# A change to a kernel

A Trainium2 kernel in Tile. Each change is traced through the code before it is run; then its result is given, and at the end why.

## The reference

~~~python
import numpy as np
def setup_inputs():
    num_nodes, num_edges, dim = 4096, 65536, 128
    src = np.random.randint(0, num_nodes, size=num_edges)
    dst = np.random.randint(0, num_nodes, size=num_edges)
    return {
        "node_features": np.random.randn(num_nodes, dim).astype(np.float32),
        "edge_index_src": src.astype(np.int32),
        "edge_index_dst": dst.astype(np.int32),
    }
def reference(node_features: np.ndarray, edge_index_src: np.ndarray,
              edge_index_dst: np.ndarray) -> np.ndarray:
    num_nodes, dim = node_features.shape
    output = np.zeros((num_nodes, dim), dtype=np.float32)
    for i in range(len(edge_index_src)):
        output[edge_index_dst[i]] += node_features[edge_index_src[i]]
    return output
import numpy as _np_drawn
_drawn = setup_inputs
def setup_inputs():
    _np_drawn.random.seed(219964988)
    return _drawn()
~~~

## The kernel

This version passes the check below.

~~~python
from contextlib import ExitStack
import concourse.bass as bass
import concourse.tile as tile
from concourse import bass_utils, mybir
from concourse._compat import with_exitstack
from concourse.masks import make_identity, make_lower_triangular
P = 128
F32 = mybir.dt.float32
BF16 = mybir.dt.bfloat16
I32 = mybir.dt.int32
U16 = mybir.dt.uint16
OP = mybir.AluOpType
AX = mybir.AxisListType
NB = 32
NCH = 24
NJ = 22
NQ = NCH // 4
GD = 8
CODE0 = 0x2000
@with_exitstack
def kernel_body(
    ctx: ExitStack,
    tc: tile.TileContext,
    node_features: bass.AP,
    edge_index_src: bass.AP,
    edge_index_dst: bass.AP,
    out: bass.AP,
):
    nc = tc.nc
    N, D = node_features.shape
    E = edge_index_src.shape[0]
    T = E // P
    src32 = edge_index_src.tensor.reshape([E]).bitcast(I32)
    dst32 = edge_index_dst.tensor.reshape([E]).bitcast(I32)
    cst = ctx.enter_context(tc.tile_pool(name="cst", bufs=1))
    flagp = ctx.enter_context(tc.tile_pool(name="flagp", bufs=1))
    fmax = flagp.tile([P, 8], F32, name="fmax")
    flag_i = flagp.tile([1, 1], I32, name="flag_i")
    ident = cst.tile([P, P], F32, name="ident")
    make_identity(nc, ident[:])
    with ExitStack() as fast:
        fast.enter_context(tc.manual_schedule())
        _fast(fast, tc, node_features, src32, dst32, out, cst, ident, fmax, flag_i, T)
    over = nc.values_load(flag_i[0:1, 0:1], min_val=0, max_val=1)
    with tc.If(over > 0):
        _general(tc, node_features, edge_index_src, edge_index_dst, out, ident)
def _fast(ctx, tc, X, src32, dst32, out, cst, ident, fmax, flag_i, T):
    nc = tc.nc
    V, S, G, PE = nc.vector, nc.scalar, nc.gpsimd, nc.tensor
    sb1 = ctx.enter_context(tc.tile_pool(name="sb1", bufs=1))
    sb2 = ctx.enter_context(tc.tile_pool(name="sb2", bufs=2))
    ps = ctx.enter_context(tc.tile_pool(name="ps", bufs=2, space=bass.MemoryType.PSUM))
    NT = NCH * NJ
    raw = sb1.tile([P, 7 * NT], I32, name="raw", tag="cum")
    rawd = raw[:, :2 * NT].rearrange("p (t w) -> p t w", w=2)
    raws = raw[:, 2 * NT:4 * NT].rearrange("p (t w) -> p t w", w=2)
    blk_i = raw[:, 4 * NT:5 * NT]
    code_i = raw[:, 5 * NT:6 * NT]
    sblk_i = raw[:, 6 * NT:]
    nc.sync.dma_start(out=rawd[:, :T, :], in_=bass.AP(dst32, 0, [[2 * T, P], [2, T], [1, 2]]))
    nc.scalar.dma_start(out=raws[:, :T, :], in_=bass.AP(src32, 0, [[2 * T, P], [2, T], [1, 2]]))
    V.memset(rawd[:, T:, :], 4096)
    V.memset(raws[:, T:, :], 0)
    identb = cst.tile([P, P], BF16, name="identb")
    V.tensor_copy(out=identb[:], in_=ident[:])
    before = cst.tile([P, P], BF16, name="before")
    G.memset(before[:], 1.0)
    G.affine_select(out=before[:], in_=before[:], pattern=[[1, P]], base=0,
                    channel_multiplier=-1, compare_op=OP.is_gt, fill=0.0)
    iota = cst.tile([P, P], U16, name="iota")
    G.iota(iota[:], pattern=[[1, P]], base=0, channel_multiplier=0)
    x3 = cst.tile([P, NB, 3, P], BF16, name="x3")
    d_lo = rawd[:, :, 0]
    s_lo = raws[:, :, 0]
    kd = sb1.tile([P, NCH * NJ], BF16, name="kd")
    kb = sb1.tile([P, NQ, NJ, 4], BF16, name="kb")
    ka = sb1.tile([P, NQ, NJ, 4], U16, name="ka")
    V.tensor_single_scalar(out=blk_i, in_=d_lo, scalar=7, op=OP.logical_shift_right)
    V.tensor_copy(out=kd[:], in_=blk_i)
    V.tensor_scalar(out=code_i, in0=s_lo, scalar1=127, scalar2=7,
                    op0=OP.bitwise_and, op1=OP.logical_shift_left)
    V.scalar_tensor_tensor(out=code_i, in0=d_lo, scalar=127, in1=code_i,
                           op0=OP.bitwise_and, op1=OP.bitwise_or)
    V.tensor_single_scalar(out=sblk_i, in_=s_lo, scalar=7, op=OP.logical_shift_right)
    def by_quad(t):
        return t.rearrange("p (j q l) -> p q j l", q=NQ, l=4)
    S.activation(out=kb[:], in_=by_quad(sblk_i), func=mybir.ActivationFunctionType.Copy, bias=1.0)
    S.activation(out=ka[:], in_=by_quad(code_i), func=mybir.ActivationFunctionType.Copy,
                 bias=float(CODE0))
    kab = ka[:].bitcast(BF16)
    JQ = NJ * NQ
    oh1 = sb1.tile([P, JQ, NB, 4], BF16, name="oh1", tag="oh")
    kdv = kd[:].rearrange("p (m l) -> p m l", l=4)
    psb = [ps.tile([P, 1024], F32, name=f"psb{h}", tag="psA") for h in range(2)]
    for b in range(NB):
        V.tensor_single_scalar(out=oh1[:, :, b, :], in_=kdv, scalar=float(b), op=OP.is_equal)
    for h in range(2):
        for j in range(NJ):
            PE.matmul(out=psb[h][:, :384], lhsT=before[:],
                      rhs=oh1[:, j * NQ:(j + 1) * NQ, 16 * h:16 * h + 16, :],
                      start=j == 0, stop=j == NJ - 1)
    v1 = {}
    def spread1(q):
        v1[q] = sb2.tile([P, NJ, 2, NB, 4], BF16, name="v1", tag="t1")
        ohq = oh1[:].rearrange("p (j q) b l -> p q j b l", q=NQ)[:, q]
        for k, key in ((0, kab), (1, kb[:])):
            V.tensor_tensor(out=v1[q][:, :, k], in0=ohq,
                            in1=key[:, q, :, None, :].to_broadcast([P, NJ, NB, 4]), op=OP.mult)
    spread1(0)
    cum1 = sb1.tile([P, NJ, NQ, NB, 4], BF16, name="cum1", tag="cum")
    oh1j = oh1[:].rearrange("p (j q) b l -> p j (q b l)", q=NQ)
    cum1j = cum1[:].rearrange("p j q b l -> p j (q b l)")
    for h in range(2):
        S.copy(out=cum1[:, 0, :, 16 * h:16 * h + 16, :],
               in_=psb[h][:, :384].rearrange("p (q b l) -> p q b l", q=NQ, b=16))
    for j in range(1, NJ):
        V.tensor_tensor(out=cum1j[:, j], in0=cum1j[:, j - 1], in1=oh1j[:, j - 1], op=OP.add)
    HJ = NJ // 2
    rank1 = sb1.tile([P, NQ, NJ, 4, 2], BF16, name="rank1")
    for h in range(2):
        js = slice(h * HJ, (h + 1) * HJ)
        V.tensor_tensor(out=cum1j[:, js], in0=cum1j[:, js], in1=oh1j[:, js], op=OP.mult)
        psr = ps.tile([P, 512], F32, name="psr", tag="misc")
        for b in range(NB):
            PE.matmul(out=psr[:, :HJ * NCH], lhsT=identb[:],
                      rhs=cum1[:, js, :, b, :].rearrange("p j q l -> p (j q) l"),
                      start=b == 0, stop=b == NB - 1)
        for k in range(2):
            S.copy(out=rank1[:, :, js, :, k],
                   in_=psr[:, :HJ * NCH].rearrange("p (j q l) -> p q j l", q=NQ, l=4))
    spread1(1)
    V.tensor_reduce(out=fmax[:, 0:1], in_=rank1[:].rearrange("p q j l k -> p (q j l k)"),
                    op=OP.max, axis=AX.X)
    sa = sb1.tile([P, NCH, NB], BF16, name="sa")
    sbk = sb1.tile([P, NCH, NB], BF16, name="sbk")
    def onehot(dst, keys2, n):
        V.tensor_tensor(
            out=dst.rearrange("p i (m k) -> p i m k", k=2),
            in0=iota[:, None, :].to_broadcast([P, n, P]).rearrange("p i (m k) -> p i m k", k=2),
            in1=keys2[:, :, None, :].to_broadcast([P, n, P // 2, 2]), op=OP.is_equal)
    for q in range(NQ):
        if q > 1:
            spread1(q)
        p1 = sb2.tile([P, NJ * 4, P], BF16, name="p1", tag="t2")
        onehot(p1[:], rank1[:, q].rearrange("p j l k -> p (j l) k"), NJ * 4)
        psm = ps.tile([P, 512], F32, name="psm", tag="misc")
        for l in range(4):
            js = [j for j in range(NJ) if j * NCH + q * 4 + l < T]
            for j in js:
                PE.matmul(out=psm[:, l * 64:(l + 1) * 64], lhsT=p1[:, j * 4 + l, :],
                          rhs=v1[q][:, j, :, :, l].rearrange("p k b -> p (k b)"),
                          start=j == js[0], stop=j == js[-1])
        pv = psm[:, :256].rearrange("p (l k b) -> p l k b", l=4, k=2)
        S.copy(out=sa[:, q * 4:q * 4 + 4, :], in_=pv[:, :, 0, :])
        S.copy(out=sbk[:, q * 4:q * 4 + 4, :], in_=pv[:, :, 1, :])
    for i in range(0, NB, 8):
        xf = sb2.tile([P, 8, P], F32, name="xf")
        nc.sync.dma_start(out=xf[:], in_=X[i * P:(i + 8) * P, :].rearrange("(s p) f -> p s f", p=P))
        for v in range(3):
            S.copy(out=x3[:, i:i + 8, v, :], in_=xf[:])
            if v < 2:
                V.tensor_tensor(out=xf[:], in0=xf[:], in1=x3[:, i:i + 8, v, :], op=OP.subtract)
    state = {}
    def pass2(g):
        d0 = g * GD
        ov2 = sb1.tile([P, 2, NCH, NB, GD], BF16, name="ov2", tag="oh")
        oh2, v2 = ov2[:, 0], ov2[:, 1]
        for s in range(NB):
            V.tensor_single_scalar(out=oh2[:, :, s, :], in_=sbk[:, :, d0:d0 + GD],
                                   scalar=float(s + 1), op=OP.is_equal)
        psb2 = ps.tile([P, 512], F32, name="psb2", tag="misc")
        for c in range(NCH):
            PE.matmul(out=psb2[:, :NB * GD], lhsT=before[:], rhs=oh2[:, c],
                      start=c == 0, stop=c == NCH - 1)
        cum2 = sb1.tile([P, NCH, NB, GD], BF16, name="cum2", tag="cum")
        S.copy(out=cum2[:, 0], in_=psb2[:, :NB * GD].rearrange("p (s d) -> p s d", s=NB))
        yield
        V.tensor_tensor(out=v2, in0=oh2,
                        in1=sa[:, :, None, d0:d0 + GD].to_broadcast([P, NCH, NB, GD]), op=OP.mult)
        yield
        for c in range(1, NCH):
            V.tensor_tensor(out=cum2[:, c], in0=cum2[:, c - 1], in1=oh2[:, c - 1], op=OP.add)
        V.tensor_tensor(out=cum2[:], in0=cum2[:], in1=oh2, op=OP.mult)
        psr = ps.tile([P, 512], F32, name="psr2", tag="misc")
        for s in range(NB):
            PE.matmul(out=psr[:, :NCH * GD], lhsT=identb[:], rhs=cum2[:, :, s, :],
                      start=s == 0, stop=s == NB - 1)
        rank2 = sb2.tile([P, GD, NCH, 2], BF16, name="rank2")
        for k in range(2):
            S.copy(out=rank2[:, :, :, k],
                   in_=psr[:, :NCH * GD].rearrange("p (c d) -> p d c", d=GD))
        yield
        V.tensor_reduce(out=fmax[:, 1 + g:2 + g], in_=rank2[:].rearrange("p d c k -> p (d c k)"),
                        op=OP.max, axis=AX.X)
        ps2 = None
        pa = sb2.tile([P, GD, NB], BF16, name="pa")
        slo2 = sb2.tile([P, GD, NB, 2], U16, name="slo2")
        dlo2 = sb2.tile([P, GD, NB, 2], U16, name="dlo2")
        for half in range(2):
            ps2 = ps.tile([P, 512], F32, name="ps2", tag="misc")
            for d in range(half * 4, half * 4 + 4):
                p2 = sb2.tile([P, NCH, P], BF16, name="p2")
                onehot(p2[:], rank2[:, d], NCH)
                for c in range(NCH):
                    PE.matmul(out=ps2[:, (d % 4) * NB:(d % 4 + 1) * NB], lhsT=p2[:, c, :],
                              rhs=v2[:, c, :, d], start=c == 0, stop=c == NCH - 1)
            hs = slice(half * 4, half * 4 + 4)
            S.copy(out=pa[:, hs], in_=ps2[:, :4 * NB].rearrange("p (d s) -> p d s", d=4))
            if half == 0:
                yield
        pau = pa[:].bitcast(U16).rearrange("p d s -> p (d s)")[:, :, None].to_broadcast(
            [P, GD * NB, 2])
        V.tensor_scalar(out=slo2[:].rearrange("p d s k -> p (d s) k"), in0=pau, scalar1=7,
                        scalar2=None, op0=OP.logical_shift_right)
        V.tensor_single_scalar(out=dlo2[:].rearrange("p d s k -> p (d s) k"), in_=pau,
                               scalar=127, op=OP.bitwise_and)
        state[g] = (slo2, dlo2)
        yield
    iotas = cst.tile([P, P], U16, name="iotas")
    G.iota(iotas[:], pattern=[[1, P]], base=CODE0 >> 7, channel_multiplier=0)
    def onehots(d):
        g, dd = divmod(d, GD)
        slo2, dlo2 = state[g]
        oh = sb2.tile([P, 2, NB, P], BF16, name="oh", tag="t2")
        ohs, ohd = oh[:, 0], oh[:, 1]
        for dst, io, keys in ((ohs, iotas, slo2), (ohd, iota, dlo2)):
            V.tensor_tensor(
                out=dst.rearrange("p i (m k) -> p i m k", k=2),
                in0=io[:, None, :].to_broadcast([P, NB, P]).rearrange("p i (m k) -> p i m k", k=2),
                in1=keys[:, dd, :, None, :].to_broadcast([P, NB, P // 2, 2]), op=OP.is_equal)
        return ohs, ohd
    def blocks(k, oh, a):
        psa = ps.tile([P, 1024], F32, name="psa", tag="psA")
        for i in range(8):
            s = k * 8 + i
            PE.matmul(out=psa[:, i * P:(i + 1) * P], lhsT=oh[0][:, s, :], rhs=oh[1][:, s, :],
                      start=True, stop=True)
        S.copy(out=a[:, k * 8:k * 8 + 8, :], in_=psa[:].rearrange("p (s m) -> p s m", s=8))
    def product(k, a, pso):
        for s in range(k * 8, k * 8 + 8):
            for v in range(3):
                PE.matmul(out=pso[:, :P], lhsT=a[:, s, :], rhs=x3[:, s, v, :],
                          start=s == 0 and v == 0, stop=s == NB - 1 and v == 2)
    def finish(d, pso):
        res = sb2.tile([P, P], F32, name="res")
        S.copy(out=res[:], in_=pso[:, :P])
        nc.sync.dma_start(out=out[d * P:(d + 1) * P, :], in_=res[:])
    for _ in pass2(0):
        pass
    gen = None
    prev = None
    for d in range(NB):
        if d % GD == 0:
            for _ in gen or ():
                pass
            gen = pass2(d // GD + 1) if d // GD + 1 < NB // GD else None
        oh = onehots(d)
        if gen is not None:
            next(gen, None)
        a = sb2.tile([P, NB, P], BF16, name="a", tag="t1")
        pso = ps.tile([P, 512], F32, name="pso", tag="pso")
        for k in range(4):
            blocks(k, oh, a)
            if prev is not None:
                product(k, prev[1], prev[2])
        if prev is not None:
            finish(prev[0], prev[2])
        prev = (d, a, pso)
    for k in range(4):
        product(k, prev[1], prev[2])
    finish(prev[0], prev[2])
    fall = cst.tile([P, 1], F32, name="fall")
    V.tensor_reduce(out=fall[:], in_=fmax[:, :1 + NB // GD], op=OP.max, axis=AX.X)
    psf = ps.tile([P, 512], F32, name="psf", tag="misc")
    PE.transpose(out=psf[:1, :P], in_=fall[:], identity=ident[:])
    fone = cst.tile([1, 1], F32, name="fone")
    V.tensor_reduce(out=fone[:], in_=psf[:1, :P], op=OP.max, axis=AX.X)
    V.tensor_single_scalar(out=flag_i[:], in_=fone[:], scalar=127.5, op=OP.is_gt)
def _general(tc, X, edge_src, edge_dst, out, ident):
    nc = tc.nc
    N, D = X.shape
    E = edge_src.shape[0]
    with ExitStack() as ctx:
        sb = ctx.enter_context(tc.tile_pool(name="gsb", bufs=1))
        ps = ctx.enter_context(tc.tile_pool(name="gps", bufs=1, space=bass.MemoryType.PSUM))
        strictL = sb.tile([P, P], F32, name="strictL")
        make_lower_triangular(nc, strictL[:], val=1.0, diag=False)
        zt = sb.tile([P, D], F32, name="zt")
        nc.vector.memset(zt[:], 0.0)
        for i in range(N // P):
            nc.gpsimd.dma_start(out=out[i * P:(i + 1) * P, :], in_=zt[:])
        idx = []
        for name, e in (("src", edge_src), ("dst", edge_dst)):
            h = e.tensor.reshape([E]).bitcast(I32)
            idx.append(bass.AP(h, 0, [[2 * P, E // P], [2, P], [1, 1]]))
        with tc.For_i(0, E // P, 1) as j:
            src_col = sb.tile([P, 1], I32, name="src_col")
            dst_col = sb.tile([P, 1], I32, name="dst_col")
            nc.gpsimd.dma_start(out=src_col[:], in_=idx[0][bass.ds(j, 1)].rearrange("o p w -> (o p) w"))
            nc.gpsimd.dma_start(out=dst_col[:], in_=idx[1][bass.ds(j, 1)].rearrange("o p w -> (o p) w"))
            rows = sb.tile([P, D], F32, name="rows")
            nc.gpsimd.indirect_dma_start(
                out=rows[:], out_offset=None, in_=X[:, :],
                in_offset=bass.IndirectOffsetOnAxis(ap=src_col[:, :1], axis=0))
            dst_f = sb.tile([P, 1], F32, name="dst_f")
            nc.vector.tensor_copy(out=dst_f[:], in_=dst_col[:])
            dst_t = ps.tile([P, P], F32, name="dst_t")
            nc.tensor.transpose(out=dst_t[:], in_=dst_f[:].to_broadcast([P, P]), identity=ident[:])
            dst_row = sb.tile([P, P], F32, name="dst_row")
            nc.vector.tensor_copy(out=dst_row[:], in_=dst_t[:])
            same = sb.tile([P, P], F32, name="same")
            nc.vector.tensor_tensor(out=same[:], in0=dst_f[:].to_broadcast([P, P]),
                                    in1=dst_row[:], op=OP.is_equal)
            earlier = sb.tile([P, P], F32, name="earlier")
            nc.vector.tensor_tensor(out=earlier[:], in0=same[:], in1=strictL[:], op=OP.mult)
            cnt = sb.tile([P, 1], F32, name="cnt")
            nc.vector.tensor_reduce(out=cnt[:], in_=earlier[:], op=OP.add, axis=AX.X)
            first = sb.tile([P, 1], F32, name="first")
            nc.vector.tensor_single_scalar(out=first[:], in_=cnt[:], scalar=0.0, op=OP.is_equal)
            sums = ps.tile([P, D], F32, name="sums")
            nc.tensor.matmul(out=sums[:], lhsT=same[:], rhs=rows[:], start=True, stop=True)
            m = sb.tile([P, D], F32, name="m")
            nc.vector.tensor_copy(out=m[:], in_=sums[:])
            use_f = sb.tile([P, 1], F32, name="use_f")
            nc.vector.tensor_scalar(out=use_f[:], in0=dst_f[:], scalar1=float(-N), scalar2=None,
                                    op0=OP.add)
            nc.vector.tensor_scalar(out=use_f[:], in0=use_f[:], scalar1=first[:, :1],
                                    scalar2=float(N), op0=OP.mult, op1=OP.add)
            use = sb.tile([P, 1], I32, name="use")
            nc.vector.tensor_copy(out=use[:], in_=use_f[:])
            nc.gpsimd.indirect_dma_start(
                out=out[:, :], out_offset=bass.IndirectOffsetOnAxis(ap=use[:, :1], axis=0),
                in_=m[:], in_offset=None, compute_op=OP.add, bounds_check=N - 1,
                oob_is_err=False)
_INS = ['node_features', 'edge_index_src', 'edge_index_dst']
_OUTS = [((4096, 128), 'float32')]
def kernel(**inputs):
    import numpy as _np
    import concourse.bacc as _bacc
    import concourse.tile as _tile
    from concourse import mybir as _mybir
    from concourse.bass_utils import run_bass_kernel_spmd as _run
    nc = _bacc.Bacc("TRN2", target_bir_lowering=False, num_devices=1)
    arrays, args = {}, []
    for name in _INS:
        a = _np.ascontiguousarray(inputs[name])
        if a.dtype.kind in "iu":
            a = a.astype(_np.int64)
        arrays[f"in_{name}_dram"] = a
        args.append(nc.dram_tensor(f"in_{name}_dram", a.shape, _mybir.dt.from_np(a.dtype), kind="ExternalInput").ap())
    for i, (shape, dtype) in enumerate(_OUTS):
        dt = _mybir.dt.from_np(_np.dtype(dtype))
        args.append(nc.dram_tensor(f"out_{i}_dram", shape, dt, kind="ExternalOutput").ap())
    with _tile.TileContext(nc) as tc:
        kernel_body(tc, *args)
    r = _run(nc, [arrays], core_ids=[0])
    got = tuple(r.results[0][f"out_{i}_dram"] for i in range(len(_OUTS)))
    return got[0]
~~~

## The check

Each version is built for the chip and then run in the instruction-level simulator with its race detector on. The run must end, and the outputs must be finite and agree with the reference within bounds. A version can fail by a data race, a semaphore race, a deadlock, NaN or inf, wrong values, a read of memory that it has not written, or a refusal by the build. The simulator fills memory that was never written with NaN and refuses most reads of bytes that still belong to an earlier tile. Tile gives a tile its slot at its first write; tiles of one tag take their slots in the order in which the code first writes them, while other ready work may be reordered; a deadlock over slots is found when the kernel is built.

## Change 1, to the kernel above

~~~diff
--- before.py
+++ after.py
@@ -14,9 +14,13 @@
 NB = 32
 NCH = 24
 NJ = 22
+NH = NCH // 2
 NQ = NCH // 4
-GD = 8
+QH = NQ // 2
 CODE0 = 0x2000
+KG = 10
+GROUPS = (6, 8, 8)
+GE = 2
 @with_exitstack
 def kernel_body(
     ctx: ExitStack,
@@ -34,24 +38,28 @@
     dst32 = edge_index_dst.tensor.reshape([E]).bitcast(I32)
     cst = ctx.enter_context(tc.tile_pool(name="cst", bufs=1))
     flagp = ctx.enter_context(tc.tile_pool(name="flagp", bufs=1))
+    dram = ctx.enter_context(tc.tile_pool(name="dram", bufs=1, space=bass.MemoryType.DRAM))
     fmax = flagp.tile([P, 8], F32, name="fmax")
     flag_i = flagp.tile([1, 1], I32, name="flag_i")
+    x3d = dram.tile([N, 3 * P], BF16, name="x3d")
     ident = cst.tile([P, P], F32, name="ident")
     make_identity(nc, ident[:])
     with ExitStack() as fast:
         fast.enter_context(tc.manual_schedule())
-        _fast(fast, tc, node_features, src32, dst32, out, cst, ident, fmax, flag_i, T)
+        _fast(fast, tc, node_features, src32, dst32, out, ident, fmax, flag_i, x3d, T)
     over = nc.values_load(flag_i[0:1, 0:1], min_val=0, max_val=1)
     with tc.If(over > 0):
         _general(tc, node_features, edge_index_src, edge_index_dst, out, ident)
-def _fast(ctx, tc, X, src32, dst32, out, cst, ident, fmax, flag_i, T):
+def _fast(ctx, tc, X, src32, dst32, out, ident, fmax, flag_i, x3d, T):
     nc = tc.nc
     V, S, G, PE = nc.vector, nc.scalar, nc.gpsimd, nc.tensor
+    COPY = mybir.ActivationFunctionType.Copy
     sb1 = ctx.enter_context(tc.tile_pool(name="sb1", bufs=1))
     sb2 = ctx.enter_context(tc.tile_pool(name="sb2", bufs=2))
+    xg = ctx.enter_context(tc.tile_pool(name="xg", bufs=6))
     ps = ctx.enter_context(tc.tile_pool(name="ps", bufs=2, space=bass.MemoryType.PSUM))
     NT = NCH * NJ
-    raw = sb1.tile([P, 7 * NT], I32, name="raw", tag="cum")
+    raw = sb1.tile([P, 7 * NT], I32, name="raw", tag="c1")
     rawd = raw[:, :2 * NT].rearrange("p (t w) -> p t w", w=2)
     raws = raw[:, 2 * NT:4 * NT].rearrange("p (t w) -> p t w", w=2)
     blk_i = raw[:, 4 * NT:5 * NT]
@@ -61,22 +69,50 @@
     nc.scalar.dma_start(out=raws[:, :T, :], in_=bass.AP(src32, 0, [[2 * T, P], [2, T], [1, 2]]))
     V.memset(rawd[:, T:, :], 4096)
     V.memset(raws[:, T:, :], 0)
-    identb = cst.tile([P, P], BF16, name="identb")
+    NX = 4
+    BX = NB // NX
+    xf = []
+    for i in range(NX):
+        xf.append(xg.tile([P, BX, P], F32, name="xf", tag="xg"))
+        nc.sync.dma_start(out=xf[i][:], in_=X[i * BX * P:(i + 1) * BX * P, :].rearrange(
+            "(s p) f -> p s f", p=P))
+    identb = sb1.tile([P, P], BF16, name="identb")
+    before = sb1.tile([P, P], BF16, name="before")
+    ones = sb1.tile([P, P], BF16, name="ones")
+    upto = sb1.tile([P, P], BF16, name="upto")
+    iota = sb1.tile([P, P], U16, name="iota")
+    iotas = sb1.tile([P, P], U16, name="iotas")
     V.tensor_copy(out=identb[:], in_=ident[:])
-    before = cst.tile([P, P], BF16, name="before")
-    G.memset(before[:], 1.0)
-    G.affine_select(out=before[:], in_=before[:], pattern=[[1, P]], base=0,
+    G.memset(ones[:], 1.0)
+    G.affine_select(out=before[:], in_=ones[:], pattern=[[1, P]], base=0,
                     channel_multiplier=-1, compare_op=OP.is_gt, fill=0.0)
-    iota = cst.tile([P, P], U16, name="iota")
+    G.affine_select(out=upto[:], in_=ones[:], pattern=[[-1, P]], base=0,
+                    channel_multiplier=1, compare_op=OP.is_ge, fill=0.0)
     G.iota(iota[:], pattern=[[1, P]], base=0, channel_multiplier=0)
-    x3 = cst.tile([P, NB, 3, P], BF16, name="x3")
+    G.iota(iotas[:], pattern=[[1, P]], base=CODE0 >> 7, channel_multiplier=0)
+    p2b = [sb1.tile([P, NCH, P], BF16, name=f"p2b{i}") for i in range(2)]
+    for t in p2b:
+        G.memset(t[:, :NH, 64:], 0.0)
+        G.memset(t[:, NH:, :64], 0.0)
     d_lo = rawd[:, :, 0]
     s_lo = raws[:, :, 0]
-    kd = sb1.tile([P, NCH * NJ], BF16, name="kd")
+    kdh = [sb1.tile([P, NJ, NH], BF16, name=f"kd{h}") for h in range(2)]
     kb = sb1.tile([P, NQ, NJ, 4], BF16, name="kb")
     ka = sb1.tile([P, NQ, NJ, 4], U16, name="ka")
     V.tensor_single_scalar(out=blk_i, in_=d_lo, scalar=7, op=OP.logical_shift_right)
-    V.tensor_copy(out=kd[:], in_=blk_i)
+    for h in range(2):
+        V.tensor_copy(out=kdh[h][:], in_=blk_i.rearrange("p (j c) -> p j c", c=NCH)[
+            :, :, h * NH:(h + 1) * NH])
+    oh1 = [sb1.tile([P, NJ, QH, NB, 4], BF16, name=f"oh1{h}", tag=f"o{h}") for h in range(2)]
+    cum1 = [None, None]
+    def oh1s(h):
+        for b in range(NB):
+            V.tensor_single_scalar(
+                out=oh1[h][:].rearrange("p j q b l -> p (j q) b l")[:, :, b, :],
+                in_=kdh[h][:].rearrange("p j (q l) -> p (j q) l", l=4),
+                scalar=float(b), op=OP.is_equal)
+    oh1s(0)
+    oh1s(1)
     V.tensor_scalar(out=code_i, in0=s_lo, scalar1=127, scalar2=7,
                     op0=OP.bitwise_and, op1=OP.logical_shift_left)
     V.scalar_tensor_tensor(out=code_i, in0=d_lo, scalar=127, in1=code_i,
@@ -84,151 +120,232 @@
     V.tensor_single_scalar(out=sblk_i, in_=s_lo, scalar=7, op=OP.logical_shift_right)
     def by_quad(t):
         return t.rearrange("p (j q l) -> p q j l", q=NQ, l=4)
-    S.activation(out=kb[:], in_=by_quad(sblk_i), func=mybir.ActivationFunctionType.Copy, bias=1.0)
-    S.activation(out=ka[:], in_=by_quad(code_i), func=mybir.ActivationFunctionType.Copy,
-                 bias=float(CODE0))
+    x3 = sb1.tile([P, NB, 3, P], BF16, name="x3")
+    def x_part(i, v):
+        S.copy(out=x3[:, i * BX:(i + 1) * BX, v, :], in_=xf[i][:])
+        if v < 2:
+            G.tensor_tensor(out=xf[i][:], in0=xf[i][:], in1=x3[:, i * BX:(i + 1) * BX, v, :],
+                            op=OP.subtract)
+        else:
+            nc.sync.dma_start(
+                out=x3d[i * BX * P:(i + 1) * BX * P, :].rearrange("(s p) w -> p s w", p=P),
+                in_=x3[:, i * BX:(i + 1) * BX, :, :].rearrange("p s v f -> p s (v f)"))
+    for i in range(NX):
+        x_part(i, 0)
+    later = {(0, 3): (0, 1), (0, 7): (1, 1), (0, 11): (2, 1), (0, 15): (3, 1),
+             (0, 19): (0, 2), (1, 1): (1, 2), (1, 5): (2, 2), (1, 9): (3, 2)}
+    def counts(h):
+        cum1[h] = sb1.tile([P, NJ, QH, NB, 4], BF16, name=f"cum1{h}", tag=f"c{h}")
+        flat = [t[h][:].rearrange("p j q b l -> p j (q b l)") for t in (cum1, oh1)]
+        for j in range(NJ):
+            if j % 2 == 0:
+                psc = ps.tile([P, 1024], F32, name="psc", tag="psA")
+            o = psc[:, (j % 2) * 512:(j % 2) * 512 + 384]
+            todo = [(before, flat[1][:, j])]
+            if j >= 1:
+                todo.append((ones, flat[1][:, j - 1]))
+            if j >= 2:
+                todo += [(upto, flat[1][:, j - 2]), (identb, flat[0][:, j - 2])]
+            for i, (w, rhs) in enumerate(todo):
+                PE.matmul(out=o, lhsT=w[:], rhs=rhs, start=i == 0, stop=i == len(todo) - 1)
+            S.copy(out=flat[0][:, j], in_=o)
+            if (h, j) == (0, 0):
+                S.activation(out=kb[:], in_=by_quad(sblk_i), func=COPY, bias=1.0)
+                S.activation(out=ka[:], in_=by_quad(code_i), func=COPY, bias=float(CODE0))
+            if (h, j) in later:
+                x_part(*later[h, j])
+    counts(0)
     kab = ka[:].bitcast(BF16)
-    JQ = NJ * NQ
-    oh1 = sb1.tile([P, JQ, NB, 4], BF16, name="oh1", tag="oh")
-    kdv = kd[:].rearrange("p (m l) -> p m l", l=4)
-    psb = [ps.tile([P, 1024], F32, name=f"psb{h}", tag="psA") for h in range(2)]
-    for b in range(NB):
-        V.tensor_single_scalar(out=oh1[:, :, b, :], in_=kdv, scalar=float(b), op=OP.is_equal)
-    for h in range(2):
-        for j in range(NJ):
-            PE.matmul(out=psb[h][:, :384], lhsT=before[:],
-                      rhs=oh1[:, j * NQ:(j + 1) * NQ, 16 * h:16 * h + 16, :],
-                      start=j == 0, stop=j == NJ - 1)
     v1 = {}
     def spread1(q):
         v1[q] = sb2.tile([P, NJ, 2, NB, 4], BF16, name="v1", tag="t1")
-        ohq = oh1[:].rearrange("p (j q) b l -> p q j b l", q=NQ)[:, q]
         for k, key in ((0, kab), (1, kb[:])):
-            V.tensor_tensor(out=v1[q][:, :, k], in0=ohq,
+            V.tensor_tensor(out=v1[q][:, :, k], in0=oh1[q // QH][:, :, q % QH],
                             in1=key[:, q, :, None, :].to_broadcast([P, NJ, NB, 4]), op=OP.mult)
-    spread1(0)
-    cum1 = sb1.tile([P, NJ, NQ, NB, 4], BF16, name="cum1", tag="cum")
-    oh1j = oh1[:].rearrange("p (j q) b l -> p j (q b l)", q=NQ)
-    cum1j = cum1[:].rearrange("p j q b l -> p j (q b l)")
-    for h in range(2):
-        S.copy(out=cum1[:, 0, :, 16 * h:16 * h + 16, :],
-               in_=psb[h][:, :384].rearrange("p (q b l) -> p q b l", q=NQ, b=16))
-    for j in range(1, NJ):
-        V.tensor_tensor(out=cum1j[:, j], in0=cum1j[:, j - 1], in1=oh1j[:, j - 1], op=OP.add)
+    rank1 = [sb1.tile([P, QH, 4, NJ, 2], BF16, name=f"rank1{h}") for h in range(2)]
     HJ = NJ // 2
-    rank1 = sb1.tile([P, NQ, NJ, 4, 2], BF16, name="rank1")
-    for h in range(2):
-        js = slice(h * HJ, (h + 1) * HJ)
-        V.tensor_tensor(out=cum1j[:, js], in0=cum1j[:, js], in1=oh1j[:, js], op=OP.mult)
-        psr = ps.tile([P, 512], F32, name="psr", tag="misc")
-        for b in range(NB):
-            PE.matmul(out=psr[:, :HJ * NCH], lhsT=identb[:],
-                      rhs=cum1[:, js, :, b, :].rearrange("p j q l -> p (j q) l"),
-                      start=b == 0, stop=b == NB - 1)
-        for k in range(2):
-            S.copy(out=rank1[:, :, js, :, k],
-                   in_=psr[:, :HJ * NCH].rearrange("p (j q l) -> p q j l", q=NQ, l=4))
-    spread1(1)
-    V.tensor_reduce(out=fmax[:, 0:1], in_=rank1[:].rearrange("p q j l k -> p (q j l k)"),
-                    op=OP.max, axis=AX.X)
+    def ranks(h):
+        for i in range(2):
+            js = slice(i * HJ, (i + 1) * HJ)
+            V.tensor_tensor(out=cum1[h][:, js], in0=cum1[h][:, js], in1=oh1[h][:, js], op=OP.mult)
+            psr = ps.tile([P, 512], F32, name="psr", tag="misc")
+            for b in range(NB):
+                PE.matmul(out=psr[:, :HJ * NH], lhsT=identb[:],
+                          rhs=cum1[h][:, js, :, b, :].rearrange("p j q l -> p (j q) l"),
+                          start=b == 0, stop=b == NB - 1)
+            for k in range(2):
+                S.copy(out=rank1[h][:, :, :, js, k],
+                       in_=psr[:, :HJ * NH].rearrange("p (j q l) -> p q l j", q=QH, l=4))
     sa = sb1.tile([P, NCH, NB], BF16, name="sa")
     sbk = sb1.tile([P, NCH, NB], BF16, name="sbk")
-    def onehot(dst, keys2, n):
+    def onehot(dst, keys2, n, m=P, io=None):
+        io = (io or iota)[:, None, :m].to_broadcast([P, n, m])
         V.tensor_tensor(
             out=dst.rearrange("p i (m k) -> p i m k", k=2),
-            in0=iota[:, None, :].to_broadcast([P, n, P]).rearrange("p i (m k) -> p i m k", k=2),
-            in1=keys2[:, :, None, :].to_broadcast([P, n, P // 2, 2]), op=OP.is_equal)
-    for q in range(NQ):
-        if q > 1:
-            spread1(q)
-        p1 = sb2.tile([P, NJ * 4, P], BF16, name="p1", tag="t2")
-        onehot(p1[:], rank1[:, q].rearrange("p j l k -> p (j l) k"), NJ * 4)
+            in0=io.rearrange("p i (m k) -> p i m k", k=2),
+            in1=keys2[:, :, None, :].to_broadcast([P, n, m // 2, 2]), op=OP.is_equal)
+    def move1(q):
         psm = ps.tile([P, 512], F32, name="psm", tag="misc")
         for l in range(4):
+            if l % 2 == 0:
+                p1 = sb2.tile([P, 2, NJ, P], BF16, name="p1", tag="t2")
+            onehot(p1[:, l % 2], rank1[q // QH][:, q % QH, l], NJ)
             js = [j for j in range(NJ) if j * NCH + q * 4 + l < T]
             for j in js:
-                PE.matmul(out=psm[:, l * 64:(l + 1) * 64], lhsT=p1[:, j * 4 + l, :],
+                PE.matmul(out=psm[:, l * 64:(l + 1) * 64], lhsT=p1[:, l % 2, j, :],
                           rhs=v1[q][:, j, :, :, l].rearrange("p k b -> p (k b)"),
                           start=j == js[0], stop=j == js[-1])
         pv = psm[:, :256].rearrange("p (l k b) -> p l k b", l=4, k=2)
         S.copy(out=sa[:, q * 4:q * 4 + 4, :], in_=pv[:, :, 0, :])
         S.copy(out=sbk[:, q * 4:q * 4 + 4, :], in_=pv[:, :, 1, :])
-    for i in range(0, NB, 8):
-        xf = sb2.tile([P, 8, P], F32, name="xf")
-        nc.sync.dma_start(out=xf[:], in_=X[i * P:(i + 8) * P, :].rearrange("(s p) f -> p s f", p=P))
-        for v in range(3):
-            S.copy(out=x3[:, i:i + 8, v, :], in_=xf[:])
-            if v < 2:
-                V.tensor_tensor(out=xf[:], in0=xf[:], in1=x3[:, i:i + 8, v, :], op=OP.subtract)
-    state = {}
+    gidx = sb1.tile([P, NCH, KG], I32, name="gidx")
+    gkey = sb1.tile([P, NCH, KG, 2], U16, name="gkey")
+    gt1 = sb1.tile([P, 4, KG], I32, name="gt1")
+    gt2 = sb1.tile([P, 4, KG], U16, name="gt2")
+    gt3 = sb1.tile([P, 4, KG], F32, name="gt3")
+    def gather_keys(q):
+        cs = slice(q * 4, q * 4 + 4)
+        code = sa[:, cs, :KG].bitcast(U16)
+        V.tensor_single_scalar(out=gt2[:], in_=code, scalar=7, op=OP.logical_shift_right)
+        V.tensor_copy(out=gt1[:], in_=gt2[:])
+        V.scalar_tensor_tensor(out=gt3[:], in0=sbk[:, cs, :KG], scalar=128.0, in1=gt1[:],
+                               op0=OP.mult, op1=OP.add)
+        V.tensor_scalar(out=gidx[:, cs, :], in0=gt3[:], scalar1=-float(P + (CODE0 >> 7)),
+                        scalar2=0.0, op0=OP.add, op1=OP.max)
+        V.tensor_scalar(out=gt3[:], in0=sbk[:, cs, :KG], scalar1=0.5, scalar2=128.0,
+                        op0=OP.is_lt, op1=OP.mult)
+        V.tensor_single_scalar(out=gt2[:], in_=code, scalar=127, op=OP.bitwise_and)
+        for k in range(2):
+            V.tensor_tensor(out=gkey[:, cs, :, k], in0=gt3[:], in1=gt2[:], op=OP.add)
+    rows = {}
+    def gather(d, q):
+        t = xg.tile([P, 4, 3 * P], BF16, name="rows", tag="xg")
+        for l in range(4):
+            G.indirect_dma_start(
+                out=t[:, l, :], out_offset=None, in_=x3d[:, :],
+                in_offset=bass.IndirectOffsetOnAxis(ap=gidx[:, q * 4 + l, d:d + 1], axis=0))
+        rows[d, q] = t
+    psg = {}
+    def gather_sum(d, q):
+        oh = sb2.tile([P, 4, P], BF16, name="ohg", bufs=6)
+        onehot(oh[:], gkey[:, q * 4:q * 4 + 4, d, :], 4)
+        if q == 0:
+            psg[d] = ps.tile([P, 512], F32, name="psg", tag=f"pso{d % 2 if d < GE else 1}", bufs=1)
+        t = rows.pop((d, q))
+        for l in range(4):
+            PE.matmul(out=psg[d][:, :3 * P], lhsT=oh[:, l, :], rhs=t[:, l, :],
+                      start=q == 0 and l == 0, stop=q == NQ - 1 and l == 3)
+        if q == NQ - 1:
+            finish(d, psg.pop(d))
+    def finish(d, pso):
+        res = sb2.tile([P, P], F32, name="res")
+        V.tensor_reduce(out=res[:], in_=pso[:, :3 * P].rearrange("p (v f) -> p f v", v=3),
+                        op=OP.add, axis=AX.X)
+        nc.sync.dma_start(out=out[d * P:(d + 1) * P, :], in_=res[:])
+    order = [(d, q) for q in range(NQ) for d in range(GE)]
+    order += [(d, q) for d in range(GE, KG) for q in range(NQ)]
+    issued, summed = 0, 0
+    def issue(n):
+        nonlocal issued
+        while issued < min(n, len(order)):
+            gather(*order[issued])
+            issued += 1
+    def add_up(n):
+        nonlocal summed
+        while summed < min(n, len(order)):
+            issue(summed + 6)
+            gather_sum(*order[summed])
+            summed += 1
+    spread1(0)
+    ranks(0)
+    counts(1)
+    for q in range(NQ):
+        if q == QH:
+            ranks(1)
+        move1(q)
+        if q + 1 < NQ:
+            spread1(q + 1)
+        else:
+            for h in range(2):
+                V.tensor_reduce(out=fmax[:, h:h + 1],
+                                in_=rank1[h][:].rearrange("p q l j k -> p (q l j k)"),
+                                op=OP.max, axis=AX.X)
+        gather_keys(q)
+        for d in range(GE):
+            if issued < 6:
+                issue(issued + 1)
+        if q >= 1:
+            add_up(GE * q)
+    first = [KG + sum(GROUPS[:g]) for g in range(len(GROUPS))]
+    keys2 = {}
     def pass2(g):
-        d0 = g * GD
-        ov2 = sb1.tile([P, 2, NCH, NB, GD], BF16, name="ov2", tag="oh")
-        oh2, v2 = ov2[:, 0], ov2[:, 1]
+        d0, gd = first[g], GROUPS[g]
+        oh2 = sb1.tile([P, NCH, NB, gd], BF16, name="oh2", tag="o0")
+        v2 = sb1.tile([P, NCH, NB, gd], BF16, name="v2", tag="o1")
         for s in range(NB):
-            V.tensor_single_scalar(out=oh2[:, :, s, :], in_=sbk[:, :, d0:d0 + GD],
+            V.tensor_single_scalar(out=oh2[:, :, s, :], in_=sbk[:, :, d0:d0 + gd],
                                    scalar=float(s + 1), op=OP.is_equal)
-        psb2 = ps.tile([P, 512], F32, name="psb2", tag="misc")
-        for c in range(NCH):
-            PE.matmul(out=psb2[:, :NB * GD], lhsT=before[:], rhs=oh2[:, c],
-                      start=c == 0, stop=c == NCH - 1)
-        cum2 = sb1.tile([P, NCH, NB, GD], BF16, name="cum2", tag="cum")
-        S.copy(out=cum2[:, 0], in_=psb2[:, :NB * GD].rearrange("p (s d) -> p s d", s=NB))
-        yield
-        V.tensor_tensor(out=v2, in0=oh2,
-                        in1=sa[:, :, None, d0:d0 + GD].to_broadcast([P, NCH, NB, GD]), op=OP.mult)
-        yield
-        for c in range(1, NCH):
-            V.tensor_tensor(out=cum2[:, c], in0=cum2[:, c - 1], in1=oh2[:, c - 1], op=OP.add)
-        V.tensor_tensor(out=cum2[:], in0=cum2[:], in1=oh2, op=OP.mult)
+        yield
+        W = NB * gd
+        psb = ps.tile([P, 512], F32, name="psb", tag="misc")
+        for h in range(2):
+            for c in range(NH):
+                PE.matmul(out=psb[:, h * W:(h + 1) * W], lhsT=before[:], rhs=oh2[:, h * NH + c],
+                          start=c == 0, stop=c == NH - 1)
+        cum2 = sb1.tile([P, NCH, NB, gd], BF16, name="cum2", tag="c0")
+        for h in range(2):
+            S.copy(out=cum2[:, h * NH],
+                   in_=psb[:, h * W:(h + 1) * W].rearrange("p (s d) -> p s d", s=NB))
+        V.tensor_tensor(out=v2[:], in0=oh2[:],
+                        in1=sa[:, :, None, d0:d0 + gd].to_broadcast([P, NCH, NB, gd]), op=OP.mult)
+        yield
+        cums = cum2[:].rearrange("p (h c) s d -> p h c s d", h=2)
+        ohs2 = oh2[:].rearrange("p (h c) s d -> p h c s d", h=2)
+        for c in range(1, NH):
+            V.tensor_tensor(out=cums[:, :, c], in0=cums[:, :, c - 1], in1=ohs2[:, :, c - 1],
+                            op=OP.add)
+        yield
+        V.tensor_tensor(out=cum2[:], in0=cum2[:], in1=oh2[:], op=OP.mult)
+        yield
         psr = ps.tile([P, 512], F32, name="psr2", tag="misc")
         for s in range(NB):
-            PE.matmul(out=psr[:, :NCH * GD], lhsT=identb[:], rhs=cum2[:, :, s, :],
+            PE.matmul(out=psr[:, :NCH * gd], lhsT=identb[:], rhs=cum2[:, :, s, :],
                       start=s == 0, stop=s == NB - 1)
-        rank2 = sb2.tile([P, GD, NCH, 2], BF16, name="rank2")
+        rank2 = sb2.tile([P, gd, NCH, 2], BF16, name="rank2")
         for k in range(2):
             S.copy(out=rank2[:, :, :, k],
-                   in_=psr[:, :NCH * GD].rearrange("p (c d) -> p d c", d=GD))
-        yield
-        V.tensor_reduce(out=fmax[:, 1 + g:2 + g], in_=rank2[:].rearrange("p d c k -> p (d c k)"),
+                   in_=psr[:, :NCH * gd].rearrange("p (c d) -> p d c", d=gd))
+        ps2 = ps.tile([P, 512], F32, name="ps2", tag="misc")
+        for d in range(gd):
+            p2 = p2b[d % 2]
+            for h in range(2):
+                cs = slice(h * NH, (h + 1) * NH)
+                onehot(p2[:, cs, h * 64:h * 64 + 64], rank2[:, d, cs], NH, 64)
+            for c in range(NCH):
+                PE.matmul(out=ps2[:, d * NB:(d + 1) * NB], lhsT=p2[:, c, :],
+                          rhs=v2[:, c, :, d], start=c == 0, stop=c == NCH - 1)
+            if d % 3 == 2 and d < gd - 1:
+                yield
+        V.tensor_reduce(out=fmax[:, 2 + g:3 + g], in_=rank2[:].rearrange("p d c k -> p (d c k)"),
                         op=OP.max, axis=AX.X)
-        ps2 = None
-        pa = sb2.tile([P, GD, NB], BF16, name="pa")
-        slo2 = sb2.tile([P, GD, NB, 2], U16, name="slo2")
-        dlo2 = sb2.tile([P, GD, NB, 2], U16, name="dlo2")
-        for half in range(2):
-            ps2 = ps.tile([P, 512], F32, name="ps2", tag="misc")
-            for d in range(half * 4, half * 4 + 4):
-                p2 = sb2.tile([P, NCH, P], BF16, name="p2")
-                onehot(p2[:], rank2[:, d], NCH)
-                for c in range(NCH):
-                    PE.matmul(out=ps2[:, (d % 4) * NB:(d % 4 + 1) * NB], lhsT=p2[:, c, :],
-                              rhs=v2[:, c, :, d], start=c == 0, stop=c == NCH - 1)
-            hs = slice(half * 4, half * 4 + 4)
-            S.copy(out=pa[:, hs], in_=ps2[:, :4 * NB].rearrange("p (d s) -> p d s", d=4))
-            if half == 0:
-                yield
+        yield
+        pa = sb2.tile([P, gd, NB], BF16, name="pa")
+        S.copy(out=pa[:], in_=ps2[:, :W].rearrange("p (d s) -> p d s", d=gd))
         pau = pa[:].bitcast(U16).rearrange("p d s -> p (d s)")[:, :, None].to_broadcast(
-            [P, GD * NB, 2])
+            [P, W, 2])
+        slo2 = sb2.tile([P, gd, NB, 2], U16, name="slo2")
+        dlo2 = sb2.tile([P, gd, NB, 2], U16, name="dlo2")
         V.tensor_scalar(out=slo2[:].rearrange("p d s k -> p (d s) k"), in0=pau, scalar1=7,
                         scalar2=None, op0=OP.logical_shift_right)
         V.tensor_single_scalar(out=dlo2[:].rearrange("p d s k -> p (d s) k"), in_=pau,
                                scalar=127, op=OP.bitwise_and)
-        state[g] = (slo2, dlo2)
-        yield
-    iotas = cst.tile([P, P], U16, name="iotas")
-    G.iota(iotas[:], pattern=[[1, P]], base=CODE0 >> 7, channel_multiplier=0)
-    def onehots(d):
-        g, dd = divmod(d, GD)
-        slo2, dlo2 = state[g]
+        keys2[g] = (slo2, dlo2)
+        yield
+    def onehots(g, i):
         oh = sb2.tile([P, 2, NB, P], BF16, name="oh", tag="t2")
-        ohs, ohd = oh[:, 0], oh[:, 1]
-        for dst, io, keys in ((ohs, iotas, slo2), (ohd, iota, dlo2)):
-            V.tensor_tensor(
-                out=dst.rearrange("p i (m k) -> p i m k", k=2),
-                in0=io[:, None, :].to_broadcast([P, NB, P]).rearrange("p i (m k) -> p i m k", k=2),
-                in1=keys[:, dd, :, None, :].to_broadcast([P, NB, P // 2, 2]), op=OP.is_equal)
-        return ohs, ohd
+        for k, io in ((0, iotas), (1, iota)):
+            onehot(oh[:, k], keys2[g][k][:, i], NB, io=io)
+        return oh[:, 0], oh[:, 1]
     def blocks(k, oh, a):
         psa = ps.tile([P, 1024], F32, name="psa", tag="psA")
         for i in range(8):
@@ -238,44 +355,47 @@
         S.copy(out=a[:, k * 8:k * 8 + 8, :], in_=psa[:].rearrange("p (s m) -> p s m", s=8))
     def product(k, a, pso):
         for s in range(k * 8, k * 8 + 8):
-            for v in range(3):
-                PE.matmul(out=pso[:, :P], lhsT=a[:, s, :], rhs=x3[:, s, v, :],
-                          start=s == 0 and v == 0, stop=s == NB - 1 and v == 2)
-    def finish(d, pso):
-        res = sb2.tile([P, P], F32, name="res")
-        S.copy(out=res[:], in_=pso[:, :P])
-        nc.sync.dma_start(out=out[d * P:(d + 1) * P, :], in_=res[:])
-    for _ in pass2(0):
-        pass
-    gen = None
+            PE.matmul(out=pso[:, :3 * P], lhsT=a[:, s, :],
+                      rhs=x3[:, s, :, :].rearrange("p v f -> p (v f)"),
+                      start=s == 0, stop=s == NB - 1)
+    STEPS = 8
+    for i, _ in enumerate(pass2(0)):
+        add_up(GE * NQ + i // 2)
+    n0 = summed
     prev = None
-    for d in range(NB):
-        if d % GD == 0:
-            for _ in gen or ():
-                pass
-            gen = pass2(d // GD + 1) if d // GD + 1 < NB // GD else None
-        oh = onehots(d)
-        if gen is not None:
-            next(gen, None)
-        a = sb2.tile([P, NB, P], BF16, name="a", tag="t1")
-        pso = ps.tile([P, 512], F32, name="pso", tag="pso")
-        for k in range(4):
-            blocks(k, oh, a)
-            if prev is not None:
-                product(k, prev[1], prev[2])
-        if prev is not None:
-            finish(prev[0], prev[2])
-        prev = (d, a, pso)
+    slot, slots = 0, sum(GROUPS)
+    for g, gd in enumerate(GROUPS):
+        gen = pass2(g + 1) if g + 1 < len(GROUPS) else iter(())
+        done = 0
+        for i in range(gd):
+            oh = onehots(g, i)
+            while done < -(-STEPS * (i + 1) // gd):
+                next(gen, None)
+                done += 1
+            a = sb2.tile([P, NB, P], BF16, name="a", tag="t1")
+            pso = ps.tile([P, 512], F32, name="pso", tag="pso0", bufs=1)
+            for k in range(4):
+                blocks(k, oh, a)
+                if prev is not None:
+                    product(k, prev[1], prev[2])
+                if prev is not None and k == 3:
+                    finish(prev[0], prev[2])
+            slot += 1
+            add_up(n0 + (len(order) - n0) * slot // slots)
+            prev = (first[g] + i, a, pso)
+        for _ in gen:
+            pass
     for k in range(4):
         product(k, prev[1], prev[2])
     finish(prev[0], prev[2])
-    fall = cst.tile([P, 1], F32, name="fall")
-    V.tensor_reduce(out=fall[:], in_=fmax[:, :1 + NB // GD], op=OP.max, axis=AX.X)
+    V.tensor_single_scalar(out=fmax[:, :2], in_=fmax[:, :2], scalar=-64.0, op=OP.add)
+    fall = sb1.tile([P, 1], F32, name="fall")
+    V.tensor_reduce(out=fall[:], in_=fmax[:, :2 + len(GROUPS)], op=OP.max, axis=AX.X)
     psf = ps.tile([P, 512], F32, name="psf", tag="misc")
     PE.transpose(out=psf[:1, :P], in_=fall[:], identity=ident[:])
-    fone = cst.tile([1, 1], F32, name="fone")
+    fone = sb1.tile([1, 1], F32, name="fone")
     V.tensor_reduce(out=fone[:], in_=psf[:1, :P], op=OP.max, axis=AX.X)
-    V.tensor_single_scalar(out=flag_i[:], in_=fone[:], scalar=127.5, op=OP.is_gt)
+    V.tensor_single_scalar(out=flag_i[:], in_=fone[:], scalar=63.5, op=OP.is_gt)
 def _general(tc, X, edge_src, edge_dst, out, ident):
     nc = tc.nc
     N, D = X.shape
~~~

### Trace

1. Hunks, in order.
- Constants: `GD` goes; `NH=12`, `QH=3`, `KG=10`, `GROUPS=(6,8,8)`, `GE=2` arrive.
- `kernel_body`: new DRAM pool with `x3d` [4096, 384] BF16.
- `_fast` set-up: pool `xg` (6 bufs); `raw` moves to tag `c1`; four `xf` loads; new `ones`, `upto`, `p2b`; `kd` and `oh1` split into halves (tags `o0`, `o1`).
- Counts: `x_part`, and `counts(h)` on tag `psA` with `cum1` on `c0`/`c1`.
- `spread1`, `ranks`, `move1`: per-half forms; PSUM tag `misc`.
- New gather path: `gidx`, `gkey`, `gt1..3`, `rows` (tag `xg`), `psg` (tags `pso0`/`pso1`), `order`, `issue`, `add_up`.
- `pass2`: 12-chunk halves, 64 ranks each; `oh2`, `v2`, `cum2` on `o0`, `o1`, `c0`.
- Main loop: 384-column products, `pso` on `pso0`; the flag threshold becomes 63.5.

2. Space. SBUF bytes per partition with 32-byte padding. `sb1`: c0, c1, o0, o1 at 16896 each make 67584; six 256-byte constants 1536; `p2b` 12288; `kd` 1088; `kb`, `ka` 2112; `x3` 24576; `rank1` 2112; `sa`, `sbk` 3072; `gidx`, `gkey` 1920; `gt` 416; `fall`, `fone` 64. That is 116768. `sb2`: t1 22528, t2 32768, `ohg` 6144, `res` 1024, `rank2` 1536, `pa` 1024, `slo2` and `dlo2` 4096, in all 69120. `xg` 24576. `ident`, `fmax` and `flag_i` 576. Total 211040. The Trainium skill (SBUF) gives about 208 KiB usable, so about 1,800 bytes remain. PSUM: psA 2x2 banks, misc 2, pso0 1, pso1 1, which is exactly 8. Both fit.

3. Does the recurrence in `counts` give a prefix? `before` keeps m - k > 0, so it counts earlier partitions of column j. `ones` adds all of column j-1. `upto` keeps k - m >= 0, and with `cum[j-2]` through `identb` it completes column j-2 and everything earlier. j=0 uses one term, j=1 two, j=2 and j=21 four. Each `psc` half is 384 columns inside its own bank, and `flat[0][:, j-2]` was copied by ScalarE two trips earlier. Counts under 256 are exact in BF16. Closed by the `todo` list.

4. Is `raw` still read when tag `c1` is taken over? `kb` and `ka` are made in `counts(0)` at j=0, the last reads of `raw`. `cum1[1]` is first written in `counts(1)`. No cycle arises, because the codes precede `counts(0)` on VectorE.

5. `xf` and `x3`: `later` names parts 1 and 2 for i=0..3, the last at (1, 9). Each store to `x3d` follows all three `x3` parts. `G.tensor_tensor` touches SBUF only, which the Trainium skill allows GpSimd. All four `xf` are finished before the gathers are coded, so the six `xg` slots can turn over.

6. Are the gather keys right where they exist? `code >> 7` is 64 + slo and `sbk` is sblk + 1. Thus `(sblk+1)*128 + 64 + slo - 192` is the source row; empty entries clamp to 0, with key 128 matching no `iota` column. Only `cs = slice(q * 4, q * 4 + 4)` is written in a call, so `gather_keys(q)` fills chunks 4q to 4q+3 and no others. No memset covers `gidx`.

7. Does each gather come after its keys? `order` begins (0,0), (1,0), (0,1), (1,1), (0,2), (1,2), (0,3), (1,3).
- q=0: `gather_keys(0)` writes chunks 0..3. The `for d in range(GE)` loop issues two gathers, (0,0) and (1,0). `issued` = 2. `if q >= 1` is false.
- q=1: `gather_keys(1)` writes chunks 4..7. Two more are issued, (0,1) and (1,1). `issued` = 4. Up to here every index is written.
- Then `add_up(GE * q)` is `add_up(2)`. With `summed` = 0 its first statement is `issue(summed + 6)`, i.e. `issue(6)`. That issues entries 4 and 5, (0,2) and (1,2).

8. The call `gather(0, 2)` uses `ap=gidx[:, q * 4 + l, d:d + 1]`, with q=2 and l=0: `gidx[:, 8, 0:1]`. Chunk 8 is written only by `gather_keys(2)`, called in the next trip of the outer loop. Could another writer have filled it? The only output naming `gidx` is the `tensor_scalar` in `gather_keys`. Could scheduling put that write first? The read is coded before the write, so dependency tracking makes the later write wait for the read instead. The `gidx` tile already has its slot from q=0, and it has a tag of its own in a one-buffer pool, so the bytes of chunk 8 have never been written.

9. The next trip of the same `while` has `summed` = 1 and calls `issue(7)`, adding (0,3), chunk 12. At q=2, `add_up(4)` calls `issue(8)` and `issue(9)`, reaching (1,3) and (0,4), again ahead of `gather_keys(3)`. At q=3, `issue(10)` and `issue(11)` reach (1,4) and (0,5) before their keys. At q=4, `issue(12)` reaches (1,5). The lookahead of six entries spans three q values, while the keys advance one q per trip.
The `if issued < 6` throttle paces the first four entries but does not bound `issue` inside `add_up`.

10. What does the gather do with those words? They are the simulator's NaN fill read as int32 row numbers for a 4096-row table. This `indirect_dma_start` gives no `bounds_check` and no `oob_is_err=False`. Either the unwritten index itself or the out-of-range row stops the run. The data is not silently usable.

11. Remaining places. In `pass2`, psb has two 256-column groups in one bank, run one after the other; the second start clears bits but not data, as the Trainium skill (PSUM) states, and group 0 is already complete. `p2b` columns outside each half are zeroed once and never rewritten. A half holds about 32 edges per source and destination block, with deviation near 5.7, so 64 ranks suffice; `-64` on the first-pass maxima matches 63.5.

12. Slots later: `pso` is declared early but first written in the next iteration's `product`, after the earlier `finish`, so one `pso0` buffer turns over. `psg[0]` is finished by `add_up(12)` during `pass2(0)`, before the first `pso` write. `rows` lookahead is six with six slots, the freed one belonging to an already coded sum. No deadlock shows.

13. Weighing. The arithmetic, the banks and the space close, though SBUF is tight. One fault is certain on every schedule: at q=1 the gather for (0,2) takes its row numbers from `gidx[:, 8, 0:1]`, which nothing has written. It is met during the first pass, long before any output comparison. The forecast is a stop on an unwritten read, or on the out-of-bounds row access it causes.

Verdict before the run: it reads memory that it has not written, or goes out of bounds (chance of passing: 4 in 100).

### Result

The version read memory that it had not written, or went out of bounds.

~~~text
RuntimeError: Attempt to read data for sbuf tensor gidx_334 (id: 34) accessed memory that's uninitialized
~~~

## Trying a fix

Steps 7 and 8 found this: the `gidx_334` of the message is the tile `gidx`, read at chunk 8 by `gather(0, 2)`. The repair must stop the lookahead at quads whose keys are written. A bound inside `issue` covers every caller, including the later overruns in step 9.

~~~diff
--- before.py
+++ after.py
@@ -245,8 +245,8 @@
     order = [(d, q) for q in range(NQ) for d in range(GE)]
     order += [(d, q) for d in range(GE, KG) for q in range(NQ)]
-    issued, summed = 0, 0
+    issued, summed, keyed = 0, 0, 0
     def issue(n):
         nonlocal issued
-        while issued < min(n, len(order)):
+        while issued < min(n, len(order)) and order[issued][1] < keyed:
             gather(*order[issued])
             issued += 1
@@ -272,4 +272,5 @@
                                 op=OP.max, axis=AX.X)
         gather_keys(q)
+        keyed = q + 1
         for d in range(GE):
             if issued < 6:
~~~

At trip q the first 2(q+1) entries of `order` have keys, while `add_up(GE * q)` sums only 2q, so `rows.pop` always finds its tile. After q=5 every entry is allowed. At most six `rows` tiles remain live, and no tile is added, so slots and space hold. Nothing after the first pass has been tested by the run, so a hidden race or wrong value is the remaining risk; the key and rank arithmetic recounts correctly. Chance of passing: 83 in 100.

The patched version passed the check.

The run confirms that the order of key writes and gathers was the fault, and that no other one stopped the check; the patched version was not run on a chip. The patch cures the fault: every gather is now coded after its keys. It gives up part of the six-entry lookahead in trips q=1 to q=4; from q=5 on it is whole. The `issue` call inside `add_up` could carry the bound instead.

## Why change 1 failed

Tile orders a read after a write only where the write is coded first, so an index must be written by an instruction coded before its gather. Before the change no such order was at stake: `_fast` had no indirect gather, and its products read all of `x3` from SBUF.

A chip would be harmed (not run): the write coded later waits for the read, so leftover SBUF words would serve as row numbers. A word inside the table would in general make `gather_sum` add a wrong row.

The trace in hindsight. Steps 7 and 8 decided it, and they hold. Step 11 is false in "psb has two 256-column groups" as a general statement: W = `NB * gd` is 192 for the first group, where `gd` is 6, and 256 only for the other two. The space sum of 211040 and the remainder of about 1,800 recount correctly.

The message settles step 10's alternative: the read of the unwritten index is reported, not an out-of-range row. The pass of the patched version supports the trace's closing of space, banks, slots and arithmetic. The trace named no second fault, and no run showed one.

To carry over. When a change adds a lookahead that issues gathers ahead of their sums, list the entries issued in each trip and compare the furthest one with the index chunks written so far; a throttle on one call site does not bound another call to the same helper.
